# A change to a kernel

A Trainium2 kernel in raw Bass. Each change is traced through the code before it is run; then its result is given, and at the end why.

## The inputs

From the reference program:

~~~python
D_MODEL = 1024
BATCH = 1
SEQ = 1024
DEPTH = 2
DEC_BATCH = 8
DEC_SEQ = 8
PAST_LEN = 2048
PAGE_SIZE = 128
N_A_LAYERS = DEPTH // 2
N_B_LAYERS = DEPTH - N_A_LAYERS
A_HEADS = 8
A_DQK = D_MODEL // 16
A_DV = D_MODEL // A_HEADS
A_CHUNK = 64
A_F_BIAS_LO = 3.0
A_F_BIAS_HI = 6.0
B_HEADS = 8
B_D_NOPE = 128
B_D_ROPE = 64
B_D_V = 128
B_KV_RANK = D_MODEL // 4
B_Q_RANK = D_MODEL // 2
Q_BLOCK = 128
ROPE_THETA = 10000.0
ATTN_SCALE = (B_D_NOPE + B_D_ROPE) ** -0.5
N_EXPERTS = 16
N_GROUPS = 4
EXPERTS_PER_GROUP = N_EXPERTS // N_GROUPS
TOP_K = 2
D_EXPERT = D_MODEL // 2
MOE_BLOCK = 128
ALPHA = (2 * DEPTH) ** 0.25
BETA = (8 * DEPTH) ** -0.25
EPS = 1e-6
kernel_name = 'yoco_mlstm_mla_grouped_moe_decoder_step'
f32 = jnp.float32
~~~

The reference program's inputs, by name, type and shape:

~~~text
x_prompt: float32 [1, 1024, 1024]
x_sample: float32 [8, 8, 1024]
cache_latent: float32 [160, 128, 256]
cache_krope: float32 [160, 128, 64]
page_table: int32 [8, 16]
state_C: float32 [1, 8, 8, 64, 128]
state_n: float32 [1, 8, 8, 64]
state_m: float32 [1, 8, 8]
c_prompt: float32 [1, 1024]
c_sample: float32 [8, 1024]
ada_w: float32 [2, 1024, 6144]
ada_b: float32 [2, 6144]
ln_g: float32 [2, 2, 1024]
ln_b: float32 [2, 2, 1024]
a_w_in: float32 [1, 1024, 3088]
a_b_gates: float32 [1, 16]
a_norm_g: float32 [1, 1024]
a_w_out: float32 [1, 1024, 1024]
b_w_kv_a: float32 [1024, 320]
b_kv_norm_g: float32 [256]
b_w_uk: float32 [256, 8, 128]
b_w_uv: float32 [256, 8, 128]
b_w_dq: float32 [1, 1024, 512]
b_q_norm_g: float32 [1, 512]
b_w_uq: float32 [1, 512, 1536]
b_w_o: float32 [1, 1024, 1024]
router_w: float32 [1024, 16]
router_b: float32 [16]
e_w_gate: float32 [2, 16, 1024, 512]
e_w_up: float32 [2, 16, 1024, 512]
e_w_down: float32 [2, 16, 512, 1024]
~~~

## The kernel

This version passes the check below. Parts that the changes do not touch are left out, as marked.

~~~python
from contextlib import ExitStack
import math
import numpy as np
import concourse.bass as bass
from concourse import mybir
F32 = mybir.dt.float32
F32R = mybir.dt.float32r
I32 = mybir.dt.int32
ALU = mybir.AluOpType
ACT = mybir.ActivationFunctionType
AX = mybir.AxisListType.X
P = 128
D = 1024
KD = D // P
HALF = 512
# ... lines 16 to 18 left out
N = SEQ + NSAMP
PT = SEQ // P
TILES = PT + 1
H = 8
DK = 64
DV = 128
AUG = DV + 1
PAIRS = H // 2
# ... lines 27 to 43 left out
SHIFT1, SCALE1, GATE1, SHIFT2, SCALE2, GATE2 = range(6)
class Shared:
    pass
def rows_of(t):
    return NSAMP if t is TILES - 1 else P
def load_mods(eng, g, dst, layer, which, sample, sem):
    at = (layer * 6 + which) * D
    if not sample:
        eng.dma_start(dst[:, :], g.mods[0:1, at:at + D].broadcast_to([P, D])).then_inc(sem, 16)
    else:
        for b in range(BATCHES):
            src = g.mods[1 + b:2 + b, at:at + D].broadcast_to([STEPS, D])
            eng.dma_start(dst[b * STEPS:(b + 1) * STEPS, :], src).then_inc(sem, 16)
# ... lines 57 to 61 left out
        def sb(n, s, d=F32):
            return ctx.enter_context(nc.sbuf_tensor(f"in_{n}", s, d))
        def sem(n):
            return nc.alloc_semaphore(f"in_{n}")
# ... lines 66 to 74 left out
        wh, wl = sb("w_upper", [P, 2, KD, HALF], F32R), sb("w_lower", [P, 2, KD, HALF], F32R)
# ... lines 76 to 83 left out
        cT, ex, sc = sb("c", [P, KD * 9]), sb("c_exp", [P, KD * 9]), sb("c_silu", [P, KD * 9])
        aout, ab = moved[:, 0:HALF], moved[:, HALF:D]
        psT = ctx.enter_context(nc.psum_tensor("in_psT", [P, KD, P], F32))
        ps = ctx.enter_context(nc.psum_tensor("in_ps", [P, 3, HALF], F32))
        psG = ctx.enter_context(nc.psum_tensor("in_psG", [P, 2, HALF], F32))
        psA = ctx.enter_context(nc.psum_tensor("in_psA", [P, HALF], F32))
        s_gw, s_gh, s_T, s_xT, s_h, s_hh, s_hl, s_hi, s_lo, s_mm, s_ev, s_gm, s_ge, s_gt, s_gc = (sem(x) for x in (
            "gate_weights_loaded", "gate_upper", "x_turned", "xT_copied", "hT_ready", "hT_upper", "hT_lower", "w_upper",
            "w_lower", "tile_summed", "tile_out", "gates_summed", "gates_out", "gates_turned", "gates_copied"))
# ... lines 93 to 97 left out
        s_st = [sem("stored_even"), sem("stored_odd"), sem("stored_sample")]
        s_c, s_exp, s_silu = sem("c_loaded"), sem("c_exp"), sem("silu_ready")
        FIRST = 4
# ... lines 101 to 130 left out
        block = ctx.enter_context(nc.Block())
# ... lines 132 to 226 left out
        def _(po):
            po.dma_start(graw[:], g.a_w_in[:, A_IN:A_IN + GATES].rearrange("(k p) n -> p k n", p=P)).then_inc(s_gw, 16)
            for c in range(1, CHUNKS):
                with po.Fori(0, KD // 2) as i:
                    for par in range(2):
                        k = i * 2 + par
                        po.wait_ge(s_lo, KD * c + k + 1)
                        po.dma_start(raw[:, par, :], g.a_w_in[bass.ds(k * P, P), c * HALF:(c + 1) * HALF]
                                     ).then_inc(s_raw[par], 16)
        def upper(act, c, i, par):
            act.wait_ge(s_raw[par], 16 * (KD // 2) * (c - 1) + 16 * i + 16)
            nc.scalar.copy(wh[:, c % 2, bass.ds(i * 2 + par, 1), :].rearrange("p o n -> p (o n)"), raw[:, par, :]
                           ).then_inc(s_hi, 1)
        def lower(v, c, i, par):
            v.wait_ge(s_hi, KD * c + i * 2 + par + 1)
            at = (slice(None), c % 2, bass.ds(i * 2 + par, 1), slice(None))
            nc.vector.tensor_tensor(wl[at].rearrange("p o n -> p (o n)"), raw[:, par, :],
                                    wh[at].rearrange("p o n -> p (o n)").bitcast(F32), ALU.subtract).then_inc(s_lo, 1)
# ... lines 245 to 497 left out
            def turn(t):
                n = rows_of(t)
                pe.wait_ge(s_x[t if t < 2 else 2 if t < 4 else 3 if t < PT else 4], 16)
                if t:
                    pe.wait_ge(s_xT, t)
                for k in range(KD):
                    mm = T.transpose(psT[:, k, 0:n], g.x[0:n, t, k * P:(k + 1) * P], g.ident[0:n, 0:n])
                mm.then_inc(s_T, 1)
# ... lines 506 to 715 left out
def stage_mlstm(nc, g):
    ORDER = (0, PT) + tuple(range(1, PT))
    LAST = len(ORDER) - 1
    S = ORDER.index(PT)
    with nc.cleanup_on_exit(), ExitStack() as ctx:
        def sb(n, s, d=F32):
# ... lines 722 to 738 stand in the diff
        psT = ctx.enter_context(nc.psum_tensor("m_psT", [P, 2, HALF], F32))
        psN = ctx.enter_context(nc.psum_tensor("m_psN", [P, 3, HALF], F32))
        psU = ctx.enter_context(nc.psum_tensor("m_psU", [P, 2, HALF], F32))
        psY = ctx.enter_context(nc.psum_tensor("m_psY", [P, 4, P], F32))
        s_T, s_S, s_N, s_U, s_Y = (sem(x) for x in ("turned", "scores", "heads_summed", "state_added", "y_turned"))
        s_tc, s_E, s_Nc, s_Yc, s_byz, s_qzT, s_qzt = (sem(x) for x in (
            "qkT_ready", "exp_ready", "heads_kept", "y_kept", "by_batch", "by_batchT_ready", "by_batch_turned"))
        s_qs, s_kw, s_sel, s_sga, s_smask, s_zero = (sem(x) for x in (
            "queries_scaled", "keys_weighted", "exp_masked", "gate_scaled", "sample_masked", "gaps_zeroed"))
        s_P, s_C, s_mv, s_y, s_set = (sem(x) for x in ("weighted", "state_ready", "variance", "y_ready", "tables_set"))
        s_qk, s_mb, s_ib, s_sg = ([sem(f"{x}_loaded{z}") for z in range(2)] for x in ("qk", "M", "inter", "gate"))
# ... lines 750 to 755 stand in the diff
        def at(i):
# ... lines 757 to 772 left out
            return a.rearrange("p (a b) -> p a b", b=32)[:, :, 0:16]
        def head_at(h, rows=slice(0, P)):
            if h < 6:
                return psN[rows, h % 2, (h // 2) * AUG:(h // 2 + 1) * AUG]
            return psN[rows, 2, (h - 6) * AUG:(h - 5) * AUG]
        @block.sync
        def _(sp):
            def rows(i, dst, src, sems):
                t, s, sample = at(i)
                if not sample:
                    sp.dma_start(dst(slice(0, P)), src(slice(t * P, t * P + P))).then_inc(sems[s], 16)
                else:
                    for a in range(4):
                        sp.dma_start(dst(slice(32 * a, 32 * a + 16)), src(slice(t * P + 16 * a, t * P + 16 * a + 16))
# ... lines 787 to 820 left out
            sp.dma_start(Cs[:], g.state).then_inc(s_cs, 16)
            for i in range(2, LAST + 1):
                if i < LAST:
                    early(i + 1)
                late(i)
# ... lines 826 to 834 stand in the diff
        def _(pe):
            T = nc.tensor
            def turn(i):
# ... lines 838 to 886 left out
            def products(i):
# ... lines 888 to 900 left out
                def carried(h):
# ... lines 902 to 904 left out
                    else:
                        for z in range(4):
                            r = slice(32 * z, 32 * z + 16)
                            T.matmul(head_at(h, r), qzT[:, h, r], Cs[:, z, h, :], start=False, stop=True,
                                     skip_group_check=True)
# ... lines 910 to 921 left out
            def turn_y(i, a):
                t, s, _ = at(i)
                pe.wait_ge(s_y, i + 1)
                if 2 * i + a >= 1:
                    pe.wait_ge(s_Yc, 2 * i + a)
# ... lines 927 to 932 stand in the diff
                if i != S:
                    add(i)
                if i < LAST:
                    turn(i + 1)
                products(i)
                if sample_part(i) is not None:
                    add_sample(i)
                if i < LAST:
                    scores(i + 1)
                if i + 1 == S:
                    turn_by_batch()
# ... lines 944 to 952 stand in the diff
            G.memset(g.x[:, 3:7, :], 0.0)
# ... lines 954 to 987 left out
            def gate(i):
# ... lines 989 to 1007 left out
                G.tensor_tensor(r, r, w, ALU.mult)
                po.drain()
                po.wait_ge(s_sg[s], loads(i))
                if i >= 1:
# ... lines 1012 to 1017 stand in the diff
            po.wait_ge(s_mb[S % 2], turn_no(S))
            G.tensor_tensor(Mb[:, S % 2, :, 0:NSAMP], Mb[:, S % 2, :, 0:NSAMP],
                            g.lmask[:].unsqueeze(1).broadcast_to([P, H, NSAMP]), ALU.subtract).then_inc(s_smask, 1)
            keys(1)
            for i in range(LAST + 1):
                if i < LAST:
                    queries(i + 1)
                if i == 0:
# ... lines 1026 to 1034 stand in the diff
            def queries_keys(i):
                act.wait_ge(s_T, i + 1)
                if i >= 1:
                    act.wait_ge(s_qs, i)
                A.copy(qT[:], psT[:, 0, :].rearrange("p (a s) -> p a s", a=PAIRS))
# ... lines 1040 to 1042 left out
            def exponentials(i):
# ... lines 1044 to 1049 left out
                for h in range(H):
                    dst = sixteen(ex[:, s, h, :]) if sample else ex[:, s, h, :]
# ... lines 1052 to 1064 left out
            def keys_by_batch():
                act.wait_ge(s_kz, 1)
                act.wait_ge(s_kw, S + 1)
                for a in range(4):
                    r = slice(32 * a, 32 * a + 16)
                    for z in range(2):
                        A.activation(kwz[r, a, :, z, :], kw[r, S % 2, :].rearrange("p (h k) -> p h k", h=H), ACT.Copy,
                                     scale=g.zmask[r, z:z + 1])
                act.drain()
                act.sem_inc(s_kwz, 1)
            def keep(i):
                s = i % 2
                act.wait_ge(s_N, i + 1)
                if i >= 2:
                    act.wait_ge(s_y, i - 1)
                for b in range(2):
                    A.copy(num[:, s, b:6:2, :], psN[:, b, 0:3 * AUG].rearrange("p (h v) -> p h v", h=3))
                A.copy(num[:, s, 6:8, :], psN[:, 2, 0:2 * AUG].rearrange("p (h v) -> p h v", h=2))
                act.drain()
                act.sem_inc(s_Nc, 1)
            def keep_y(i, a):
                t, s, sample = at(i)
                act.wait_ge(s_Y, 2 * i + a + 1)
                if sample:
                    A.copy(g.mixT[:, 4 * a:4 * a + 4, SEQ:N].rearrange("p k (a b) -> p k a b", b=16),
                           psY[:].rearrange("p k (a b) -> p k a b", b=32)[:, :, :, 0:16]).then_inc(s_Yc, 1)
                else:
                    A.copy(g.mixT[:, 4 * a:4 * a + 4, t * P:(t + 1) * P], psY[:]).then_inc(s_Yc, 1)
            def decay(i):
                z = sample_part(i)
                act.wait_ge(s_N, S + 1)
# ... lines 1096 to 1101 stand in the diff
            exponentials(1)
            for i in range(LAST + 1):
                if i < LAST:
                    queries_keys(i + 1)
                if i + 1 == S:
# ... lines 1107 to 1112 stand in the diff
                    for z in range(2):
                        A.copy(qzT[:, 4 * z:4 * z + 4, :], psU[:, z, :].rearrange("p (h t) -> p h t", h=4))
                    act.drain()
                    act.sem_inc(s_qzT, 1)
                if i + 2 <= LAST:
                    exponentials(i + 2)
                if i == S:
                    keys_by_batch()
# ... lines 1121 to 1129 stand in the diff
            V.tensor_scalar(kfac[:], g.factors[:, 2, :, :], DK ** -0.5, None, ALU.mult)
            V.memset(power[:], -0.5)
            V.memset(va[:, 0:2, :, DV:AUG], 1.0)
# ... lines 1133 to 1193 left out
            def leave(i):
                s = i % 2
                v.wait_ge(s_sga, i + 1)
                if i >= 2:
                    v.wait_ge(s_Y, 2 * (i - 1))
                for h in range(H):
                    V.scalar_tensor_tensor(out=y[:, s, h * DV:(h + 1) * DV], in0=num[:, s, h, 0:DV],
                                           scalar=mv[:, s, h, 0:1], in1=sga[:, h * DV:(h + 1) * DV],
# ... lines 1202 to 1220 stand in the diff
        def sem(n):
# ... lines 1222 to 1234 stand in the diff
        land = [raw[:, 0, :], raw[:, 1, :], h2[:, 0, :], h2[:, 1, :], hT[:].rearrange("p k t -> p (k t)"), z[:, :],
                raw[:, 0, :], raw[:, 1, :]]
        gateS, scaleS = raw[:, 0, :], raw[:, 1, :]
        ps = ctx.enter_context(nc.psum_tensor(f"o{layer}_ps", [P, 2, D], F32))
        psT = ctx.enter_context(nc.psum_tensor(f"o{layer}_psT", [P, KD, P], F32))
# ... lines 1240 to 1248 stand in the diff
        s_again = [sem(f"x_again{j}") for j in range(3)]
        s_sample = sem("sample_mods_loaded")
        s_st = [sem("h2_stored0"), sem("h2_stored1")]
        block = ctx.enter_context(nc.Block())
        PARTS = ((0, 1), (1, 4), (4, PT))
        @block.sync
        def _(sp):
            def again(j):
# ... lines 1257 to 1270 stand in the diff
            load_mods(sp, g, shift, layer, SHIFT2, False, s_ld)
            sp.wait_ge(s_rz, 1)
            sp.dma_start(rw[:, :, 0:E], g.router_w.rearrange("(k p) e -> p k e", p=P)).then_inc(s_rw, 16)
# ... lines 1274 to 1280 stand in the diff
                n = rows_of(t)
                sp.wait_ge(s_h2, t + 1)
                sp.dma_start(g.h2[t * P:t * P + n, :], h2[0:n, t % 2, :]).then_inc(s_st[t % 2], 16)
            sp.wait_ge(s_st[0], 16 * (PT // 2 + 1))
            sp.wait_ge(s_st[1], 16 * (PT // 2))
        @block.tensor
        def _(pe):
            T = nc.tensor
# ... lines 1289 to 1295 stand in the diff
                    if t == 0:
                        pe.wait_ge(s_lo, k + 1)
# ... lines 1298 to 1306 stand in the diff
                n = rows_of(t)
                pe.wait_ge(s_h2, t + 1)
                if t >= 1:
                    pe.wait_ge(s_hT, t)
                for k in range(KD):
                    mm = T.transpose(psT[:, k, 0:n], h2[0:n, t % 2, k * P:(k + 1) * P], g.ident[0:n, 0:n])
                mm.then_inc(s_T, 1)
            def logits(t):
# ... lines 1315 to 1324 left out
            def fold_logits(t):
                n = rows_of(t)
                pe.wait_ge(s_Rc, t + 1)
                if t >= 1:
                    pe.wait_ge(s_done, t)
# ... lines 1330 to 1356 stand in the diff
                act.wait_ge(s_var, t + 1)
                S.activation(sd[0:n, :], sd[0:n, :], ACT.Sqrt).then_inc(s_sd, 1)
            def copy_turned(t):
                n = rows_of(t)
                act.wait_ge(s_T, t + 1)
# ... lines 1362 to 1364 left out
            def logits_out(t):
                n = rows_of(t)
                act.wait_ge(s_L, t + 1)
                S.copy(g.logits[0:n, t, :], psL[0:n, 0:E]).then_inc(s_done, 1)
            def parts_out(t):
# ... lines 1370 to 1392 stand in the diff
            logits_out(LAST - 2)
            parts_out(LAST - 1)
            copy_turned(LAST)
            logits_out(LAST - 1)
            parts_out(LAST)
            logits_out(LAST)
        @block.vector
        def _(v):
# ... lines 1401 to 1411 left out
            def lower(t):
                n, par = rows_of(t), t % 2
                v.wait_ge(s_mh, t + 1)
                V.tensor_tensor(ml[:, par, :, 0:n], g.mixT[:, :, t * P:t * P + n], mh[:, par, :, 0:n].bitcast(F32),
# ... lines 1416 to 1427 stand in the diff
                v.drain()
# ... lines 1429 to 1445 left out
            def h2_of(t, source, factor, add, plus):
                n, o = rows_of(t), h2[0:rows_of(t), t % 2, :]
                if t >= 2:
                    v.wait_ge(s_st[t % 2], 16 * (t // 2))
                    v.wait_ge(s_T, t - 1)
# ... lines 1451 to 1466 stand in the diff
                    v.wait_ge(s_ld, 64)
                finish_x(t)
                h2_of(t, g.x[:, t, :], scale, shift, 1.0)
# ... lines 1470 to 1482 left out
def stage_experts(nc, g, layer):
    with nc.cleanup_on_exit(), ExitStack() as ctx:
        def sb(n, s, d=F32):
            return ctx.enter_context(nc.sbuf_tensor(f"e{layer}_{n}", s, d))
        def sem(n):
            return nc.alloc_semaphore(f"e{layer}_{n}")
        UNIT = KD * FE
        PIECES = 4
        PC = UNIT // PIECES
        raw = sb("raw", [P, 3, UNIT])
        wh = sb("wh", [P, 3, UNIT], F32R)
        routing_at = nc.sbuf_base + UNIT * 4
        wl = sb("wl", [P, 3, UNIT], F32R)
# ... lines 1496 to 1502 left out
        psG = ctx.enter_context(nc.psum_tensor(f"e{layer}_psG", [P, 2, FE], F32))
# ... lines 1504 to 1506 left out
        s_hi = [sem(f"upper_parts{z}") for z in range(3)]
        s_lo = [sem(f"lower_parts{z}") for z in range(3)]
# ... lines 1509 to 1511 left out
        s_silu, s_hid, s_ht, s_hh, s_hl, s_out, s_st, s_fill, s_end = (sem(n) for n in (
            "silu_ready", "hidden_ready", "hidden_turned", "hT_upper", "hT_lower", "y_out", "y_stored", "unused_filled", "passed"))
        s_ld, s_e, s_oh, s_cnt, s_hot, s_num, s_tab = (sem(x) for x in (
            "side_loaded", "exp_ready", "choices", "counted", "places_ready", "tokens_summed", "tables_ready"))
        block = ctx.enter_context(nc.Block())
# ... lines 1517 to 1681 left out
            def upper(z, b, pieces=range(PIECES)):
                act.wait_ge(s_raw[z], b * 16 + 16)
                for c in pieces:
                    S.copy(wh[:, z, c * PC:(c + 1) * PC], raw[:, z, c * PC:(c + 1) * PC]).then_inc(s_hi[z], 1)
# ... lines 1686 to 1759 left out
            def lower(z, b, pieces=range(PIECES)):
                for c in pieces:
                    v.wait_ge(s_hi[z], b * PIECES + PIECES + c + 1)
                    at = slice(c * PC, (c + 1) * PC)
                    V.tensor_tensor(wl[:, z, at], raw[:, z, at], wh[:, z, at].bitcast(F32), ALU.subtract
                                    ).then_inc(s_lo[z], 1)
# ... lines 1766 to 1956 left out
def stage_combine(nc, g, layer, last):
    with nc.cleanup_on_exit(), ExitStack() as ctx:
        def sb(n, s, d=F32):
            return ctx.enter_context(nc.sbuf_tensor(f"c{layer}_{n}", s, d))
        def sem(n):
            return nc.alloc_semaphore(f"c{layer}_{n}")
# ... lines 1963 to 1966 left out
        lg, lbS, gate = sb("lg", [P, D]), sb("lb_sample", [NSAMP, D]), sb("gate", [P, 2, D])
        lb33, both_rows, ones = sb("lb33", [33, D]), sb("lb_rows", [33, D], F32R), sb("ones33", [33, P], F32R)
        ya, yb = sb("ya", [P, RING, D]), sb("yb", [P, RING, D])
        psN = ctx.enter_context(nc.psum_tensor(f"c{layer}_psN", [P, 2, D], F32))
        s_zero, s_lb, s_lg, s_lbS, s_gate, s_gateS, s_row, s_low = (sem(x) for x in (
            "rows_zeroed", "lb_loaded", "lg_loaded", "lb_sample_loaded", "gate_loaded", "gate_sample_loaded",
            "lb_upper", "lb_lower"))
        s_first, s_both, s_mean, s_ss, s_dev, s_cen, s_rec, s_diag, s_mm, s_x, s_st = (sem(x) for x in (
            "first_weighted", "both_summed", "mean_ready", "squares_summed", "deviation", "centred", "reciprocal",
            "diagonal_ready", "scaled", "x_ready", "y_stored"))
        s_g = [sem(f"rows_gathered{r}") for r in range(RING)]
        block = ctx.enter_context(nc.Block())
# ... lines 1979 to 2129 left out
    LAST = TILES - 1
    with nc.cleanup_on_exit(), ExitStack() as ctx:
        def sb(n, s, d=F32):
            return ctx.enter_context(nc.sbuf_tensor(f"l_{n}", s, d))
        def sem(n):
            return nc.alloc_semaphore(f"l_{n}")
# ... lines 2136 to 2147 left out
        lg, lb, gate = sb("lg", [P, D]), sb("lb", [P, D]), sb("gate", [P, D])
        x_sample = gate[0:NSAMP, :]
        scale, shift = sb("scale", [P, D]), sb("shift", [P, D])
# ... lines 2151 to 2156 left out
        rows, feat, gain = sb("rows", [4 * KD, P]), sb("features", [P, 4, KD]), sb("gain", [P, KD])
# ... lines 2158 to 2161 left out
        psT = ctx.enter_context(nc.psum_tensor("l_psT", [P, KD, P], F32))
# ... lines 2163 to 2170 left out
        s_gate, s_gateS, s_ln, s_mods, s_side, s_wdq = (sem(x) for x in (
            "gate_loaded", "gate_sample_loaded", "norm_loaded", "mods_loaded", "side_loaded", "wdq_loaded"))
        s_first, s_gated, s_mid, s_var, s_dev, s_off, s_zn, s_h = (sem(x) for x in (
            "first_weighted", "gated", "y_used", "variance", "deviation", "offset_ready", "normalised_x",
            "h_ready"))
        s_g = [sem("rows_gathered0"), sem("rows_gathered1")]
        s_T, s_xh, s_xl, s_mm, s_ss, s_ms, s_root, s_nrm, s_post, s_out, s_cql, s_hT, s_hTc = (sem(x) for x in (
            "turned", "x_upper", "x_lower", "projected", "squares_summed", "mean_squares", "roots", "normalised",
            "latents_turned", "latents_out", "cq_lower", "h_turned", "h_copied"))
        s_st = [sem("rows_stored0"), sem("rows_stored1")]
        s_kept = [sem("x_kept0"), sem("x_kept1")]
        block = ctx.enter_context(nc.Block())
# ... lines 2183 to 2251 left out
            def turn(i, z):
                t, n = i, rows_of(i)
                pe.wait_ge(s_zn, i + 1)
                if i >= 1:
                    pe.wait_ge(s_xl, 2 * (i - 1) + z + 1)
                for k in range(4 * z, 4 * z + 4):
                    mm = T.transpose(psT[:, k, 0:n], g.x[0:n, t, k * P:(k + 1) * P], g.ident[0:n, 0:n])
                mm.then_inc(s_T, 1)
# ... lines 2260 to 2326 left out
            def upper(k):
                act.wait_ge(s_vec, 1)
                act.wait_ge(s_raw[k], 32)
                S.activation(whk[:, k, :], raw[:, k, 0:KVA], ACT.Copy, scale=feat[:, 0, k:k + 1])
                S.activation(whq[:, k, :], raw[:, k, KVA:], ACT.Copy, scale=gain[:, k:k + 1])
                act.drain()
                act.sem_inc(s_up, 1)
# ... lines 2334 to 2434 left out
            def lower(k):
                v.wait_ge(s_up, k + 1)
                V.scalar_tensor_tensor(out=wlk[:, k, :], in0=raw[:, k, 0:KVA], scalar=feat[:, 0, k:k + 1],
                                       in1=whk[:, k, :].bitcast(F32), op0=ALU.mult, op1=ALU.subtract)
                V.scalar_tensor_tensor(out=wlq[:, k, :], in0=raw[:, k, KVA:], scalar=gain[:, k:k + 1],
                                       in1=whq[:, k, :].bitcast(F32), op0=ALU.mult, op1=ALU.subtract)
                v.drain()
                v.sem_inc(s_low, 1)
# ... lines 2443 to 2572 left out
        def sb(n, s, d=F32):
            return ctx.enter_context(nc.sbuf_tensor(f"a_{n}", s, d))
        def sem(n):
            return nc.alloc_semaphore(f"a_{n}")
# ... lines 2577 to 2585 left out
        qn, kT = sb("qn", [P, SEQ]), sb("kT", [P, SEQ])
# ... lines 2587 to 2606 left out
        s_c, s_w, s_wh, s_wl, s_job, s_ja, s_jv, s_swap, s_qr, s_S, s_max, s_exp, s_nrm, s_T, s_pT, s_o, s_oa, s_ov = (
            sem(x) for x in (
                "trig_loaded", "weights_loaded", "wq_upper", "wq_lower", "job_summed", "jobs_out_act", "jobs_out_dve",
                "halves_swapped", "q_rope_ready", "scores", "maxima", "exp_ready", "weights_ready", "weights_turned",
                "pT_ready", "outputs_summed", "outputs_out", "outputs_added"))
# ... lines 2612 to 2616 left out
        s_ln = sem("norm_loaded")
# ... lines 2618 to 2622 left out
        block = ctx.enter_context(nc.Block())
# ... lines 2624 to 2851 left out
                def turn(t, i, c):
                    pe.wait_ge(s_nrm, h * TILE_COUNT + t + 1)
                    pe.wait_ge(s_pT, h * TILE_COUNT + t + 1)
                    for j in range(4 if i is None else i + 1):
                        mm = T.transpose(psP[:, j, :], pb[:, t % 2, j * P:(j + 1) * P], g.ident[:])
                    if c == 3:
                        mm = T.transpose(psP[0:STEPS, 4, :], pb[:, t % 2, HALF:HALF + STEPS], g.ident[:])
                    mm.then_inc(s_T, 1)
# ... lines 2860 to 3066 left out
            def lower(pair, par2):
                v.wait_ge(s_wh, pair * 2 + par2 + 1)
                V.tensor_tensor(wnl[:], wn[:], wnh[:].bitcast(F32), ALU.subtract).then_inc(s_wl, 1)
                if not par2:
                    v.wait_ge(s_wrh, pair + 1)
                    V.tensor_tensor(wrl[:], wr[:], wrh[:].bitcast(F32), ALU.subtract).then_inc(s_wrl, 1)
# ... lines 3073 to 3277 left out
def build(nc, ins, const, outs, stages=99):
    g = Shared()
    g.x_prompt = ins["x_prompt"]
    g.x_sample = ins["x_sample"]
# ... lines 3282 to 3288 left out
    g.a_norm_g = ins["a_norm_g"]
    g.a_w_out = ins["a_w_out"]
# ... lines 3291 to 3318 left out
    ctx = ExitStack()
    with ctx:
        def dram(n, s, d=F32):
            return nc.dram_tensor(n, s, d, kind="Internal").ap()
        def sb(n, s, d=F32):
            return ctx.enter_context(nc.sbuf_tensor(n, s, d))
# ... lines 3325 to 3348 left out
        g.logits = sb("logits", [P, TILES, E])
        g.weight = sb("weight", [P, 2, TILES])
# ... lines 3351 to 3354 left out
        with ExitStack() as gated:
            def gsb(n, s):
                return gated.enter_context(nc.sbuf_tensor(n, s, F32))
# ... lines 3358 to 3360 left out
            g.decay = gsb("decay", [P, PAIRS, PT])
# ... lines 3362 to 3372 stand in the diff
            stage_combine(nc, g, 0, True)
        g.mix_at = -(-nc.sbuf_base // 32) * 32
        with nc.sbuf_tensor("mixT1", [P, KD, N], F32) as g.mixT:
            with ExitStack() as attending:
                def asb(n, s):
                    return attending.enter_context(nc.sbuf_tensor(n, s, F32))
# ... lines 3379 to 3382 left out
                g.s_first = [attending.enter_context(nc.semaphore(f"first_weights{h}")) for h in range(H)]
# ... lines 3384 to 3396 left out
def kernel(**inputs):
# ... lines 3398 to 3416 left out
    Cs, ns = cs[None, ..., :DV], cs[None, ..., DV]
# ... lines 3418 to 3422 left out
~~~

## The check

Each version is built for the chip and then run in the instruction-level simulator with its race detector on. The run must end, and the outputs must be finite and agree with the reference within bounds. A version can fail by a data race, a semaphore race, a deadlock, NaN or inf, wrong values, a read of memory that it has not written, or a refusal by the build. The simulator fills memory that was never written with NaN and refuses most reads of bytes that still belong to an earlier tile.

## Change 1, to the kernel above

~~~diff
--- before.py
+++ after.py
@@ -722,17 +722,31 @@
             return ctx.enter_context(nc.sbuf_tensor(f"m_{n}", s, d))
         def sem(n):
             return nc.alloc_semaphore(f"m_{n}")
-        qk, va, sig = sb("qk", [P, 2, D]), sb("va", [P, 3, H, AUG]), sb("sig", [P, 2, D])
-        Mb, iB = sb("Mb", [P, 2, H, P]), sb("iB", [P, 2, PAIRS, P])
-        ex = sb("ex", [P, 2, H, P])
-        qT, kT, qsT = sb("qT", [P, PAIRS, P]), sb("kT", [P, PAIRS, P]), sb("qsT", [P, 2, PAIRS, P])
-        kw = sb("kw", [P, 2, H * DK])
+        va, sig = sb("va", [P, 3, H, AUG]), sb("sig", [P, 2, D])
         kfac = sb("kfac", [P, TILES, H])
-        C, Cs = sb("C", [P, 2, PAIRS, AUG]), sb("Cs", [P, 4, H, AUG])
+        C = sb("C", [P, 2, PAIRS, AUG])
         num, sga, y = sb("num", [P, 2, H, AUG]), sb("sga", [P, D]), sb("y", [P, 2, D])
         st, mv = sb("st", [P, H, 6]), sb("mv", [P, 2, H, 2])
         dn, inv = sb("dn", [P, H]), sb("inv", [P, 2, H])
         vr, rt, nw, power = sb("vr", [P, H]), sb("rt", [P, H]), sb("nw", [P, H]), sb("power", [P, H])
+        ng = sb("norm", [P, KD])
+        weights_at = [g.early_at + 2 * (KD - 1 - k) * D * 4 for k in range(KD)]
+        others_end = nc.sbuf_base
+        kw, qsT = sb("kw", [P, 2, H * DK]), sb("qsT", [P, 2, PAIRS, P])
+        ex = sb("ex", [P, 2, H, P])
+        ex_end = nc.sbuf_base
+        kT, qT = sb("kT", [P, PAIRS, P]), sb("qT", [P, PAIRS, P])
+        turned_end = nc.sbuf_base
+        iB, qk = sb("iB", [P, 2, PAIRS, P]), sb("qk", [P, 2, D])
+        qk_end = nc.sbuf_base
+        Mb = sb("Mb", [P, 2, H, P])
+        Mb_end = nc.sbuf_base
+        Cs = sb("Cs", [P, 4, H, AUG])
+        assert others_end <= weights_at[7] and ex_end <= weights_at[5]
+        assert turned_end <= weights_at[4] and qk_end <= weights_at[3] and Mb_end <= weights_at[2]
+        assert nc.sbuf_base <= weights_at[0]
+        land = [g.x[:, r, :] for r in (1, 7, 8, 2, 3, 4, 5, 6)]
+        wh, wl = ([g.o_w[:, KD - 1 - k, z, :] for k in range(KD)] for z in range(2))
         qz = g.x[:, 0, :].rearrange("p (h z k) -> p h z k", h=H, z=2)
         kwz = g.x[:, 3:7, :].rearrange("p a (h z k) -> p a h z k", h=H, z=2)
         qzT = g.x[:, 2, :].rearrange("p (h t) -> p h t", h=H)
@@ -750,6 +764,9 @@
         s_va = [sem(f"values_loaded{z}") for z in range(3)]
         s_cs, s_st, s_dec = sem("state_loaded"), sem("states_stored"), sem("state_decayed")
         s_kz, s_kwz = sem("batch_keys_zeroed"), sem("keys_by_batch")
+        s_w = [sem(f"out_w_loaded{k}") for k in range(KD)]
+        s_ng, s_side, s_hi, s_lo, s_mh, s_ml, s_out = (sem(x) for x in (
+            "out_norm_loaded", "out_side_loaded", "out_w_upper", "out_w_lower", "mix_upper", "mix_lower", "tile_projected"))
         block = ctx.enter_context(nc.Block())
         def half(h):
             return slice(DK * (h % 2), DK * (h % 2) + DK)
@@ -826,9 +843,17 @@
                 if i == S + 6:
                     sp.wait_ge(s_C, parts_added(S + 4))
                     sp.dma_start(g.C_s, Cs[:]).then_inc(s_st, 16)
+                    sp.dma_start(ng[:], g.a_norm_g).then_inc(s_ng, 16)
+                    for k in range(3):
+                        sp.dma_start(land[k], g.a_w_out[k * P:(k + 1) * P, :]).then_inc(s_w[k], 16)
+            for k in range(3, KD):
+                sp.dma_start(land[k], g.a_w_out[k * P:(k + 1) * P, :]).then_inc(s_w[k], 16)
+            load_mods(sp, g, g.o_gate, 0, GATE1, False, s_side)
+            sp.dma_start(g.x[:, 0, :], g.x_prompt[0:P, :]).then_inc(s_side, 16)
             sp.wait_ge(s_C, parts_added(LAST))
             sp.dma_start(g.C_p, C[:, PT % 2, :, :]).then_inc(s_st, 16)
             sp.wait_ge(s_st, 32)
+            sp.wait_ge(s_side, 32)
         def loads(i):
             return turn_no(i) + (48 if i >= S and i % 2 == S % 2 else 0)
         @block.tensor
@@ -927,6 +952,26 @@
                 for k in range(4):
                     mm = T.transpose(psY[:, k, :], y[:, s, (4 * a + k) * P:(4 * a + k + 1) * P], g.ident[:])
                 mm.then_inc(s_Y, 1)
+            def project(t, ks):
+                if ks[0] == 0:
+                    pe.wait_ge(s_ml, t + 1)
+                    if t == 0:
+                        pe.wait_ge(s_P, LAST + 1)
+                    else:
+                        pe.wait_ge(s_Nc, LAST + 1)
+                for k in ks:
+                    if t == 0:
+                        pe.wait_ge(s_lo, k + 1)
+                    for c in range(2):
+                        dst = psT[:, c, :] if t == 0 else psN[:, c, :]
+                        cols = slice(c * HALF, (c + 1) * HALF)
+                        T.matmul(dst, g.o_mh[:, t, k, :], wh[k][:, cols], start=(k == 0), stop=False,
+                                 skip_group_check=True)
+                        T.matmul(dst, g.o_mh[:, t, k, :], wl[k][:, cols], start=False, stop=False, skip_group_check=True)
+                        mm = T.matmul(dst, g.o_ml[:, t, k, :], wh[k][:, cols], start=False, stop=(k == KD - 1),
+                                      skip_group_check=True)
+                if ks[-1] == KD - 1:
+                    mm.then_inc(s_out, 1)
             turn(0)
             scores(0)
             for i in range(LAST + 1):
@@ -944,9 +989,13 @@
                 if i >= 2:
                     turn_y(i - 2, 0)
                     turn_y(i - 2, 1)
-            for i in (LAST - 1, LAST):
-                for a in range(2):
-                    turn_y(i, a)
+            project(0, range(KD))
+            for a in range(2):
+                turn_y(LAST - 1, a)
+            project(1, range(KD // 2))
+            for a in range(2):
+                turn_y(LAST, a)
+            project(1, range(KD // 2, KD))
         @block.gpsimd
         def _(po):
             G = nc.gpsimd
@@ -1012,6 +1061,10 @@
                     po.wait_ge(s_y, i)
                 G.tensor_tensor(by_head(sga[:]), by_head(sig[:, s, :]), r.unsqueeze(2).broadcast_to([P, H, DV]),
                                 ALU.mult).then_inc(s_sga, 1)
+            def lower_mix(t):
+                po.wait_ge(s_mh, t + 1)
+                G.tensor_tensor(g.o_ml[:, t % 2, :, :], g.mixT[:, :, t * P:(t + 1) * P],
+                                g.o_mh[:, t % 2, :, :].bitcast(F32), ALU.subtract).then_inc(s_ml, 1)
             keys(0)
             queries(0)
             causal(0)
@@ -1026,9 +1079,13 @@
                     causal(1)
                 if i + 2 <= LAST:
                     causal(i + 2)
+                if i == LAST - 1:
+                    lower_mix(0)
+                    lower_mix(1)
                 gate(i)
                 if i + 2 <= LAST:
                     keys(i + 2)
+            lower_mix(2)
         @block.scalar
         def _(act):
             A = nc.scalar
@@ -1096,6 +1153,11 @@
                 for h in range(H):
                     c = A.activation(Cs[:, z, h, :], Cs[:, z, h, :], ACT.Copy, scale=g.decayS[:, z, h:h + 1])
                 c.then_inc(s_dec, 1)
+            def upper_w(k):
+                act.wait_ge(s_w[k], 16)
+                A.activation(wh[k], land[k], ACT.Copy, scale=ng[:, k:k + 1]).then_inc(s_hi, 1)
+            def upper_mix(t):
+                A.copy(g.o_mh[:, t % 2, :, :], g.mixT[:, :, t * P:(t + 1) * P]).then_inc(s_mh, 1)
             queries_keys(0)
             exponentials(0)
             act.wait_ge(s_zero, 1)
@@ -1107,6 +1169,21 @@
                     by_batch()
                 if sample_part(i) is not None:
                     decay(i)
+                if i == LAST - 1:
+                    upper_mix(0)
+                    upper_mix(1)
+                    act.wait_ge(s_ng, 16)
+                    upper_w(0)
+                if i == LAST:
+                    act.wait_ge(s_st, 16)
+                    upper_w(1)
+                    upper_w(2)
+                    upper_w(3)
+                    act.wait_ge(s_kw, LAST + 1)
+                    act.wait_ge(s_qs, LAST + 1)
+                    upper_w(4)
+                    act.wait_ge(s_S, LAST + 1)
+                    upper_w(5)
                 keep(i)
                 if i + 1 == S:
                     act.wait_ge(s_qzt, 1)
@@ -1121,9 +1198,14 @@
                 if i >= 2:
                     keep_y(i - 2, 0)
                     keep_y(i - 2, 1)
-            for i in (LAST - 1, LAST):
-                for a in range(2):
-                    keep_y(i, a)
+            upper_w(6)
+            upper_w(7)
+            for a in range(2):
+                keep_y(LAST - 1, a)
+            act.wait_ge(s_out, 1)
+            upper_mix(2)
+            for a in range(2):
+                keep_y(LAST, a)
         @block.vector
         def _(v):
             V = nc.vector
@@ -1202,19 +1284,32 @@
                                            op0=ALU.subtract, op1=ALU.mult)
                 v.drain()
                 v.sem_inc(s_y, 1)
+            def lower_w(k):
+                v.wait_ge(s_hi, k + 1)
+                V.scalar_tensor_tensor(out=wl[k], in0=land[k], scalar=ng[:, k:k + 1], in1=wh[k].bitcast(F32),
+                                       op0=ALU.mult, op1=ALU.subtract).then_inc(s_lo, 1)
             weigh(0)
             for i in range(LAST + 1):
                 if i != S:
                     states(i)
                 if sample_part(i) is not None:
                     sample_states(i)
+                if i == LAST - 1:
+                    lower_w(0)
+                    lower_w(1)
+                if i == LAST:
+                    for k in range(2, 6):
+                        lower_w(k)
                 if i < LAST:
                     weigh(i + 1)
                 variances(i)
+                if i == LAST:
+                    lower_w(6)
+                    lower_w(7)
                 if i >= 1:
                     leave(i - 1)
             leave(LAST)
-def stage_out_proj(nc, g, layer, weight, x_prompt, x_sample, norm=None):
+def stage_out_proj(nc, g, layer, weight, x_prompt, x_sample):
     with nc.cleanup_on_exit(), ExitStack() as ctx:
         def sb(n, s, d=F32):
             return ctx.enter_context(nc.sbuf_tensor(f"o{layer}_{n}", s, d))
@@ -1222,13 +1317,10 @@
             return nc.alloc_semaphore(f"o{layer}_{n}")
         LAST = TILES - 1
         raw = sb("w_raw", [P, 2, D])
-        wh, wl = sb("w_upper", [P, KD, D], F32R), sb("w_lower", [P, KD, D], F32R)
         rw = sb("rw", [P, KD, 32])
-        mh, ml = sb("mix_upper", [P, 2, KD, P], F32R), sb("mix_lower", [P, 2, KD, P], F32R)
         z, stats, mv, sd = sb("z", [P, D]), sb("stats", [P, 2, 6]), sb("mv", [P, 2]), sb("sd", [P, 1])
         lg, lb = sb("lg", [P, D]), sb("lb", [P, D])
-        ng = sb("norm", [P, KD])
-        gate, scale, shift = sb("gate", [P, D]), sb("scale", [P, D]), sb("shift", [P, D])
+        scale, shift = sb("scale", [P, D]), sb("shift", [P, D])
         h2 = sb("h2", [P, 2, D])
         hT = sb("hT", [P, KD, P])
         shiftS = sb("shift_sample", [P, D])
@@ -1240,9 +1332,19 @@
         psR = ctx.enter_context(nc.psum_tensor(f"o{layer}_psR", [P, HALF], F32))
         psL = ctx.enter_context(nc.psum_tensor(f"o{layer}_psL", [P, HALF], F32))
         parts, fold = sb("logit_parts", [P, P]), sb("fold", [P, E])
+        if layer == 0:
+            assert nc.sbuf_base <= g.early_at
+            halves, gate, mh, ml = g.o_w, g.o_gate, g.o_mh, g.o_ml
+            EARLY = 2
+        else:
+            halves, gate = sb("w_halves", [P, KD, 2, D], F32R), sb("gate", [P, D])
+            mh, ml = sb("mix_upper", [P, 2, KD, P], F32R), sb("mix_lower", [P, 2, KD, P], F32R)
+            EARLY = 0
+        wh, wl = ([halves[:, KD - 1 - k, z, :] for k in range(KD)] for z in range(2))
+        SPLIT = EARLY + 1 if EARLY else 0
         s_rz, s_fold, s_Rc, s_L = (sem(x) for x in ("router_zeroed", "fold_ready", "parts_out", "logits_folded"))
-        s_hi, s_lo, s_ld, s_gate, s_rw, s_ng, s_mh, s_ml, s_Y, s_read, s_var, s_sd, s_h2, s_T, s_hT, s_R, s_done = (
-            sem(x) for x in ("w_upper", "w_lower", "side_loaded", "gate_loaded", "router_loaded", "norm_loaded", "mix_upper",
+        s_hi, s_lo, s_ld, s_gate, s_rw, s_mh, s_ml, s_Y, s_read, s_var, s_sd, s_h2, s_T, s_hT, s_R, s_done = (
+            sem(x) for x in ("w_upper", "w_lower", "side_loaded", "gate_loaded", "router_loaded", "mix_upper",
                              "mix_lower", "y_summed", "y_read", "variance", "deviation", "h2_ready", "h2_turned", "h2T_ready",
                              "logits_summed", "logits_out"))
         s_w = [sem(f"w_loaded{k}") for k in range(KD)]
@@ -1257,14 +1359,13 @@
                 lo, hi = PARTS[j]
                 sp.dma_start(g.x[:, lo:hi, :], x_prompt[lo * P:hi * P, :].rearrange("(t p) d -> p t d", p=P)
                              ).then_inc(s_again[j], 16)
-            if norm is not None:
-                sp.dma_start(ng[:], norm).then_inc(s_ng, 16)
-            for k in range(KD):
-                if k >= 6:
-                    sp.wait_ge(s_lo, k - 5)
-                sp.dma_start(land[k], weight[k * P:(k + 1) * P, :]).then_inc(s_w[k], 16)
-            load_mods(sp, g, gate, layer, GATE1, False, s_gate)
-            again(0)
+            if not EARLY:
+                for k in range(KD):
+                    if k >= 6:
+                        sp.wait_ge(s_lo, k - 5)
+                    sp.dma_start(land[k], weight[k * P:(k + 1) * P, :]).then_inc(s_w[k], 16)
+                load_mods(sp, g, gate, layer, GATE1, False, s_gate)
+                again(0)
             sp.dma_start(lg[:], g.ln_g[2 * layer:2 * layer + 1, :].broadcast_to([P, D])).then_inc(s_ld, 16)
             sp.dma_start(lb[:], g.ln_b[2 * layer:2 * layer + 1, :].broadcast_to([P, D])).then_inc(s_ld, 16)
             load_mods(sp, g, scale, layer, SCALE2, False, s_ld)
@@ -1274,7 +1375,8 @@
             again(1)
             again(2)
             sp.dma_start(g.x[0:NSAMP, PT, :], x_sample).then_inc(s_again[2], 16)
-            sp.wait_ge(s_lo, KD)
+            if not EARLY:
+                sp.wait_ge(s_lo, KD)
             for which, dst in ((GATE1, gateS), (SCALE2, scaleS), (SHIFT2, shiftS)):
                 load_mods(sp, g, dst, layer, which, True, s_sample)
             for t in range(TILES):
@@ -1289,7 +1391,8 @@
             def project(t, ks):
                 n, par = rows_of(t), t % 2
                 if ks[0] == 0:
-                    pe.wait_ge(s_ml, t + 1)
+                    if t >= SPLIT:
+                        pe.wait_ge(s_ml, t + 1 - SPLIT)
                     if t >= 2:
                         pe.wait_ge(s_read, t - 1)
                 for k in ks:
@@ -1298,9 +1401,9 @@
                     up, lw = mh[:, par, k, 0:n], ml[:, par, k, 0:n]
                     for c in range(2):
                         dst, cols = ps[0:n, par, c * HALF:(c + 1) * HALF], slice(c * HALF, (c + 1) * HALF)
-                        T.matmul(dst, up, wh[:, k, cols], start=(k == 0), stop=False)
-                        T.matmul(dst, up, wl[:, k, cols], start=False, stop=False)
-                        mm = T.matmul(dst, lw, wh[:, k, cols], start=False, stop=(k == KD - 1))
+                        T.matmul(dst, up, wh[k][:, cols], start=(k == 0), stop=False)
+                        T.matmul(dst, up, wl[k][:, cols], start=False, stop=False)
+                        mm = T.matmul(dst, lw, wh[k][:, cols], start=False, stop=(k == KD - 1))
                 if ks[-1] == KD - 1:
                     mm.then_inc(s_Y, 1)
             def turn(t):
@@ -1330,27 +1433,34 @@
                 else:
                     pe.wait_ge(s_fold, 1)
                 T.matmul(psL[0:n, 0:E], parts[:, 0:n], fold[:], start=True, stop=True).then_inc(s_L, 1)
-            project(0, range(KD))
-            project(1, range(KD))
-            for t in range(TILES - 2):
-                project(t + 2, range(KD // 2))
+            FIRST = 3 if EARLY else 2
+            for t in range(EARLY, FIRST):
+                project(t, range(KD))
+            for t in range(TILES):
+                if t + FIRST < TILES:
+                    project(t + FIRST, range(KD // 2))
                 turn(t)
                 if t >= 1:
                     fold_logits(t - 1)
-                project(t + 2, range(KD // 2, KD))
-                logits(t)
-            for t in (LAST - 1, LAST):
-                turn(t)
-                fold_logits(t - 1)
+                if t + FIRST < TILES:
+                    project(t + FIRST, range(KD // 2, KD))
                 logits(t)
             fold_logits(LAST)
+        if EARLY:
+            @block.gpsimd
+            def _(po):
+                for t in range(SPLIT, TILES):
+                    n, par = rows_of(t), t % 2
+                    po.wait_ge(s_mh, t + 1 - SPLIT)
+                    nc.gpsimd.tensor_tensor(ml[:, par, :, 0:n], g.mixT[:, :, t * P:t * P + n],
+                                            mh[:, par, :, 0:n].bitcast(F32), ALU.subtract).then_inc(s_ml, 1)
         @block.scalar
         def _(act):
             S = nc.scalar
             def upper(t):
                 n, par = rows_of(t), t % 2
-                if t >= 2:
-                    act.wait_ge(s_Y, t - 1)
+                if t - 2 >= EARLY:
+                    act.wait_ge(s_Y, t - 1 - EARLY)
                 S.copy(mh[:, par, :, 0:n], g.mixT[:, :, t * P:t * P + n]).then_inc(s_mh, 1)
             def deviation(t):
                 n = rows_of(t)
@@ -1370,23 +1480,23 @@
                 n = rows_of(t)
                 act.wait_ge(s_R, t + 1)
                 S.copy(parts[:, 0:n], psR[:, 0:n]).then_inc(s_Rc, 1)
-            upper(0)
-            if norm is not None:
-                act.wait_ge(s_ng, 16)
-            for k in range(KD):
-                act.wait_ge(s_w[k], 16)
-                if norm is not None:
-                    S.activation(wh[:, k, :], land[k], ACT.Copy, scale=ng[:, k:k + 1]).then_inc(s_hi, 1)
-                else:
-                    S.copy(wh[:, k, :], land[k]).then_inc(s_hi, 1)
-            upper(1)
+            if EARLY:
+                upper(3)
+            else:
+                upper(0)
+                for k in range(KD):
+                    act.wait_ge(s_w[k], 16)
+                    S.copy(wh[k], land[k]).then_inc(s_hi, 1)
+                upper(1)
             for t in range(TILES):
                 if t >= 3:
                     logits_out(t - 3)
                 if t >= 2:
                     parts_out(t - 2)
-                if t + 2 < TILES:
+                if t + 2 < TILES and not EARLY:
                     upper(t + 2)
+                if t + 4 < TILES and EARLY:
+                    upper(t + 4)
                 deviation(t)
                 if t >= 1:
                     copy_turned(t - 1)
@@ -1416,12 +1526,14 @@
                                 ALU.subtract).then_inc(s_ml, 1)
             def normalise(t):
                 n, par = rows_of(t), t % 2
-                v.wait_ge(s_Y, t + 1)
+                if t >= EARLY:
+                    v.wait_ge(s_Y, t + 1 - EARLY)
                 V.tensor_tensor(z[0:n, :], ps[0:n, par, :], (gate if t < PT else gateS)[0:n, :], ALU.mult
                                 ).then_inc(s_read, 1)
-                if t + 2 < TILES:
+                if t + 2 < TILES and not EARLY:
                     lower(t + 2)
-                v.wait_ge(s_again[0 if t == 0 else 1 if t < 4 else 2], 32 if t >= 4 else 16)
+                if t > 0 or not EARLY:
+                    v.wait_ge(s_again[0 if t == 0 else 1 if t < 4 else 2], 32 if t >= 4 else 16)
                 v.drain()
                 V.scalar_tensor_tensor(out=z[0:n, :], in0=g.x[0:n, t, :], scalar=ALPHA, in1=z[0:n, :],
                                        op0=ALU.mult, op1=ALU.add)
@@ -1451,16 +1563,13 @@
                 V.scalar_tensor_tensor(out=o, in0=factor[0:n, :], scalar=plus, in1=source, op0=ALU.add, op1=ALU.mult)
                 v.drain()
                 V.tensor_tensor(o, o, add[0:n, :], ALU.add).then_inc(s_h2, 1)
-            lower(0)
-            for k in range(KD):
-                v.wait_ge(s_hi, k + 1)
-                if norm is not None:
-                    V.scalar_tensor_tensor(out=wl[:, k, :], in0=land[k], scalar=ng[:, k:k + 1],
-                                           in1=wh[:, k, :].bitcast(F32), op0=ALU.mult, op1=ALU.subtract).then_inc(s_lo, 1)
-                else:
-                    V.tensor_tensor(wl[:, k, :], land[k], wh[:, k, :].bitcast(F32), ALU.subtract).then_inc(s_lo, 1)
-            lower(1)
-            v.wait_ge(s_gate, 16)
+            if not EARLY:
+                lower(0)
+                for k in range(KD):
+                    v.wait_ge(s_hi, k + 1)
+                    V.tensor_tensor(wl[k], land[k], wh[k].bitcast(F32), ALU.subtract).then_inc(s_lo, 1)
+                lower(1)
+                v.wait_ge(s_gate, 16)
             for t in range(PT):
                 normalise(t)
                 if t == 0:
@@ -3362,11 +3471,18 @@
             g.decayS = gsb("decay_sample", [P, 4, H])
             if stages >= 2:
                 stage_front(nc, g)
+            early_at = nc.sbuf_usable_end // 32 * 32 - (2 * KD + 5) * D * 4
+            g.early_at = early_at
+            g.o_w = nc.alloc_sbuf_tensor_at("o0_w_halves", [P, KD, 2, D], F32R, offset=early_at)
+            early_at += 2 * KD * D * 4
+            g.o_gate = nc.alloc_sbuf_tensor_at("o0_gate", [P, D], F32, offset=early_at)
+            g.o_mh = nc.alloc_sbuf_tensor_at("o0_mix_upper", [P, 2, KD, P], F32R, offset=early_at + D * 4)
+            g.o_ml = nc.alloc_sbuf_tensor_at("o0_mix_lower", [P, 2, KD, P], F32R, offset=early_at + 3 * D * 4)
             with nc.sbuf_tensor("mixT0", [P, KD, N], F32) as g.mixT:
                 if stages >= 4:
                     stage_mlstm(nc, g)
                 if stages >= 5:
-                    stage_out_proj(nc, g, 0, g.a_w_out, g.x_prompt, g.x_sample, g.a_norm_g)
+                    stage_out_proj(nc, g, 0, g.a_w_out, g.x_prompt, g.x_sample)
         if stages >= 7:
             stage_experts(nc, g, 0)
         if stages == 8:
~~~

### Trace

1. Hunks in order.
- `stage_mlstm` allocations: reordered, adds `ng`, `weights_at`, asserts, `land` (slots 1, 7, 8, 2, 3, 4, 5, 6 of `g.x`), `wh`/`wl` as views of `g.o_w`.
- New semaphores `s_w[0..7]`, `s_ng`, `s_side`, `s_hi`, `s_lo`, `s_mh`, `s_ml`, `s_out`.
- SP: loads `ng` and `land[0..2]` at `i == S + 6`, then `land[3..7]`, `g.o_gate`, `g.x[:, 0, :]` after the loop.
- PE: `project(0)` into `psT`, `project(1)` into `psN[:, 0:2]`.
- Pool: `lower_mix` writes `g.o_ml`.
- ACT: `upper_w`, `upper_mix`.
- DVE: `lower_w`.
- `stage_out_proj`: `EARLY = 2`, `SPLIT = 3`, `FIRST = 3` for layer 0, shifted waits, a Pool block for `ml`.
- `build`: `g.o_w`, `g.o_gate`, `g.o_mh`, `g.o_ml` at fixed offsets near the top of SBUF.

2. Constants. `ORDER = (0, 8, 1, ..., 7)`, `LAST = 8`, `S = 1`, so `S + 6 = 7`. The SP loop runs i = 2..8. `wh[k]` starts at `early_at + 2*(7-k)*4096`, equal to `weights_at[k]`, and `wl[k]` takes the next 4096 bytes.

3. Which mLSTM tiles lie under which weights? Sizes per partition: `kw` 4096, `qsT` 4096, `ex` 8192, `kT` 2048, `qT` 2048, `iB` 4096, `qk` 8192, `Mb` 8192, `Cs` 16512, together 57472 bytes. The asserts need the end at or below `early_at + 57344`. The totals below `others_end` depend on omitted allocations, so the asserts cannot be evaluated. By the asserts `Cs` may lie under weights 1 and 2, which makes it the tile that meets the first weight writes after `upper_w(0)`.

4. ACT at i = 7: `upper_mix(0)`, `upper_mix(1)` read tiles 0 and 1 of `g.mixT`. Tile 0 was written by `keep_y(0)` at i = 2, tile 1 by `keep_y(2)` at i = 4. Later `keep_y` calls wait on `s_Y`, whose `turn_y` waited on `s_Yc`, so those writes are complete. `upper_w(0)` waits `s_ng >= 16` and `s_w[0] >= 16`, and writes at `weights_at[0]`, above all tiles. Closed by the last assert.

5. ACT at i = 8: `act.wait_ge(s_st, 16)` precedes `upper_w(1..3)`. Can two DMAs meet that 16? The `g.C_p` store follows `sp.wait_ge(s_C, parts_added(LAST))`. On DVE, `states(8)` comes after `lower_w(1)`, which waits `s_hi >= 2`, raised by `upper_w(1)`, after ACT's wait. Only the `g.C_s` store can supply the 16, so `Cs` has been read out before `wh[1]` is written.

6. Is there a cycle from `lower_w(1)` at DVE i = 7? It needs ACT to finish iteration 7: `keep(7)` waits `s_N >= 8`, and `keep_y(5)` needs `s_y >= 6`. `weigh(7)` and `leave(5)` were issued at DVE i = 6, and `states(7)` precedes `lower_w(0)`. `weigh(8)` comes later, but `products(8)` is first needed by `keep(8)`, which follows `upper_w(5)`. `upper_w(1)` is therefore reachable.

7. `upper_w(3)` waits `s_w[3]`, loaded after SP's `late(8)`. The waits inside `late` are left out. `upper_w(5)` waits `s_S >= 9`. PE issues `scores(8)` in iteration 7, before `products(8)`. DVE at i = 8 runs `lower_w(2..5)`, needing `s_hi >= 6`, then `variances(8)`, then `lower_w(6)`, `lower_w(7)`. ACT reaches `upper_w(6)` after `keep_y(6)`, needing `s_y >= 7` from `leave(6)` at DVE i = 7. `leave(7)` follows `lower_w(7)`, and PE's `turn_y(7)` follows `project(0)`. No printed wait points backwards.

8. Loads of `land[3..7]` into `g.x` slots 2, 3, 4, 5, 6, which are `qzT` and `kwz`, and the reload of slot 0, which is `qz`. SP passed `s_C >= parts_added(5)` before them. `qz` and `qzT` are used by steps i ≤ 1. `kwz` is read by `add_sample`, whose results DVE folds into `Cs` before raising `s_C`, and the passing code stores `Cs` on that same count, so every `add_sample` has ended. Slots 1, 7, 8 have no printed user in this stage; lines 757 to 772 and 787 to 820 are left out.

9. Aliased readers. `wh[7]`, `wl[7]`, `wh[6]`, `wl[6]` may cover `kw`, `qsT`, `ex`. `upper_w(6)` and `upper_w(7)` follow `keep(8)` with `s_N >= 9`, and DVE has passed `states(8)` and `weigh(8)` before `lower_w(6)`. The ACT writes against `add(8)`: PE issues `add(8)` before `products(8)`, and the Trainium skill, PSUM — Partial Sum Buffer, states that matmuls complete in program order. `upper_w(4)` follows `s_kw >= 9` and `s_qs >= 9`, covering Pool's reads of `qk` and `iB`. `upper_w(2)` and `upper_w(3)` may cover `Mb`, last read by `exponentials(8)` at i = 6 on ACT itself, ahead of the drain in `keep(7)`.

10. Pool. `lower_mix(0)`, `lower_mix(1)` at i = 7 wait `s_mh >= 1, 2`. Operands are all SBUF, legal for GpSimd. `lower_mix(2)` waits `s_mh >= 3`, from `upper_mix(2)` behind `s_out >= 1`, so `project(0)` has finished reading slot 0 of `g.o_mh` and `g.o_ml`. `project(1)` reads slot 1 only.

11. PSUM across the stages. `m_psT` takes banks 0 and 1, `m_psN` banks 2 to 4. The out-projection's `ps` of shape `[P, 2, D]` is allocated first: `ps[:, 0]` in banks 0 and 1, `ps[:, 1]` in banks 2 and 3. The addresses match. Now the question: who writes `ps[:, 0, :]` under the name `o0_ps` before its first read? For layer 0, `normalise(0)` skips the wait (`if t >= EARLY`) and at once runs `V.tensor_tensor(z[0:n, :], ps[0:n, par, :], gate..., ALU.mult)`. The first PE write to `o0_ps` is `project(2)`, which waits `s_read >= 1`, raised by that very read. So the read comes first on every schedule. The bytes were last written under `m_psT`, a tensor released when `stage_mlstm` ended. `normalise(1)` reads `ps[:, 1]` likewise, last written under `m_psN`. No printed line hands these bytes to `o0_ps`; the SBUF hand-overs use tensors allocated in `build`, the PSUM one does not. This is a read of bytes that still belong to an earlier tile.

12. Remaining waits of `stage_out_proj`, layer 0. `project(2)` uses slot 0 filled by `upper_mix(2)` and `lower_mix(2)`. `project(3)` waits `s_ml >= 1` and `s_read >= 2`; DVE's `normalise(1)` precedes anything needing `turn(0)`. `upper(4)` waits `s_Y >= 1`, from `project(2)`. `upper(8)` at t = 4 waits `s_Y >= 5`, from `project(6)`. `normalise(8)` waits `s_Y >= 7`, and tiles 2 to 8 give 7. Counts agree.

13. Layer 1: `FIRST = 2`, `range(0, 2)` gives `project(0)`, `project(1)`, and the merged loop issues the old order. PE's `s_lo` wait at t = 0 keeps its producer. Unchanged in effect.

14. Weighing. The mLSTM waits close or rest on omitted lines, and the asserts cannot be summed, leaving a build refusal or an aliasing race possible only. Within the mLSTM stage each `wh[k]` is written before it is read. The fault certain on every schedule is the read of `ps[0:n, 0, :]` in `normalise(0)`, whose bytes were last written as `m_psT`. The forecast is that the simulator refuses that read.

Verdict before the run: it reads memory that it has not written, or goes out of bounds (chance of passing: 27 in 100).

### Result

The version read memory that it had not written, or went out of bounds.

~~~text
RuntimeError: Attempt to read data for psum tensor o0_ps (id: 9) accessed memory that's potentially conflicting with
  - m_psT (line 753, 
~~~

## Trying a fix

Step 11 found it: `o0_ps` (id 9) is the tensor read, and line 753 belongs to `m_psT`; the message is cut there. A repair can give both stages one PSUM owner, also for `m_psN` under `normalise(1)`. `psR` takes the spare bank, keeping eight.

~~~diff
--- before.py
+++ after.py
@@ -751,6 +751,6 @@
         kwz = g.x[:, 3:7, :].rearrange("p a (h z k) -> p a h z k", h=H, z=2)
         qzT = g.x[:, 2, :].rearrange("p (h t) -> p h t", h=H)
-        psT = ctx.enter_context(nc.psum_tensor("m_psT", [P, 2, HALF], F32))
-        psN = ctx.enter_context(nc.psum_tensor("m_psN", [P, 3, HALF], F32))
+        psT = g.early_ps[:, 0:2 * HALF].rearrange("p (c n) -> p c n", c=2)
+        psN = g.early_ps[:, 2 * HALF:5 * HALF].rearrange("p (c n) -> p c n", c=3)
         psU = ctx.enter_context(nc.psum_tensor("m_psU", [P, 2, HALF], F32))
         psY = ctx.enter_context(nc.psum_tensor("m_psY", [P, 4, P], F32))
@@ -1328,7 +1328,13 @@
                 raw[:, 0, :], raw[:, 1, :]]
         gateS, scaleS = raw[:, 0, :], raw[:, 1, :]
-        ps = ctx.enter_context(nc.psum_tensor(f"o{layer}_ps", [P, 2, D], F32))
+        if layer == 0:
+            ps = g.early_ps[:, 0:2 * D].rearrange("p (c n) -> p c n", c=2)
+        else:
+            ps = ctx.enter_context(nc.psum_tensor(f"o{layer}_ps", [P, 2, D], F32))
         psT = ctx.enter_context(nc.psum_tensor(f"o{layer}_psT", [P, KD, P], F32))
-        psR = ctx.enter_context(nc.psum_tensor(f"o{layer}_psR", [P, HALF], F32))
+        if layer == 0:
+            psR = g.early_ps[:, 4 * HALF:5 * HALF]
+        else:
+            psR = ctx.enter_context(nc.psum_tensor(f"o{layer}_psR", [P, HALF], F32))
         psL = ctx.enter_context(nc.psum_tensor(f"o{layer}_psL", [P, HALF], F32))
         parts, fold = sb("logit_parts", [P, P]), sb("fold", [P, E])
@@ -3479,5 +3485,6 @@
             g.o_mh = nc.alloc_sbuf_tensor_at("o0_mix_upper", [P, 2, KD, P], F32R, offset=early_at + D * 4)
             g.o_ml = nc.alloc_sbuf_tensor_at("o0_mix_lower", [P, 2, KD, P], F32R, offset=early_at + 3 * D * 4)
-            with nc.sbuf_tensor("mixT0", [P, KD, N], F32) as g.mixT:
+            with nc.sbuf_tensor("mixT0", [P, KD, N], F32) as g.mixT, \
+                    nc.psum_tensor("early_ps", [P, 5 * HALF], F32) as g.early_ps:
                 if stages >= 4:
                     stage_mlstm(nc, g)
~~~

One tensor opened in `build` now owns the five banks through both stages, so `normalise(0)` and `normalise(1)` read bytes that `project` wrote under the same owner. Five banks plus `psU` and `psY`, or plus `psT` and `psL`, make eight. Risks are a left-out use of `psT`, `psN` or `psR` that needs a tensor handle, and a later fault that the refused read hid. A pass is somewhat likelier than not. Chance of passing: 66 in 100.

The patched version passed the check.

The pass confirms that both stages can share one PSUM owner and that the left-out uses of `psT`, `psN` and `psR` accept views; the patched version was not run on a chip. The patch removes the refusal, because the writer and the reader now use views of one tensor, `early_ps`. If the bank numbers of step 11 hold, `normalise(0)` and `normalise(1)` read the same bytes at the same addresses as before, so for a chip the patch changes no value and only quiets the check. What it adds to the program is that the shared address no longer depends on the order of allocation. It adds no wait and gives up no part of the change, though layer 0's `psR` loses its own tensor. No hunk was tested alone, and no other printed place needs mending.

## Why change 1 failed

The rule comes from the check: most reads of bytes that still belong to an earlier tile are refused. The read line stood in the original kernel, where `v.wait_ge(s_Y, t + 1)` put a write by `project` to the same tensor ahead of it.

The Trainium skill, PSUM — Partial Sum Buffer, states that nothing resets PSUM data within a process, so if the banks match as step 11 counts them, likely only the checker objects (not run on a chip).

The trace in hindsight. Step 11 decided it. One clause of step 9 is false: `upper_w(2)` cannot cover `Mb`, because the assert `Mb_end <= weights_at[2]` puts `Mb` wholly below `wh[2]`. The clause has no bearing on the fault. The bank numbers of step 11 assumed allocation from bank 0 in order; the message confirms the overlap with `m_psT` only. The read in `normalise(1)` was never reported by itself, and the patched version covers it too.

Steps 3, 7 and 8 rested on left-out lines, step 9 on a layout inferred from the asserts. The program built, so the asserts of step 3 held. The patched version leaves the waits and the SBUF aliasing of the change as they were and ran to its end with the race detector on, so the check found no deadlock and no race in steps 4 to 10 and 12.

To carry over. When a change hands results in PSUM or SBUF from one stage to the next, check that the reader's tensor is the one the writer wrote and that it stays allocated across both stages. A new tensor at the same address has no writer until something writes it under its own name.
